# A change to a kernel

A Trainium2 kernel in raw Bass. Each change is traced through the code before it is run; then its result is given, and at the end why.

## The inputs

From the reference program:

~~~python
D_MODEL = 2048
BATCH = 1
SEQ = 256
DEPTH = 1
EPS = 1e-6
SSD_WIDTH = D_MODEL // 2
SSD_HEAD_DIM = 64
SSD_HEADS = SSD_WIDTH // SSD_HEAD_DIM
SSD_GROUPS = 2
SSD_STATE = 128
SSD_CONV = 4
SSD_CHUNK = 128
ATT_WIDTH = D_MODEL - SSD_WIDTH
ATT_HEAD_DIM = 128
ATT_HEADS = ATT_WIDTH // ATT_HEAD_DIM
ATT_KV_HEADS = 4
IDX_HEADS = 16
IDX_HEAD_DIM = 64
IDX_TOPK_MAX = 256
Q_BLOCK = 128
D_FF = 4 * D_MODEL
MIX_WIDTH = SSD_WIDTH + ATT_WIDTH
DT_COL_SCALE = 0.1
N_Z = SSD_WIDTH
N_BC = SSD_GROUPS * SSD_STATE
CONV_CH = SSD_WIDTH + 2 * N_BC
N_DT = SSD_HEADS
N_Q = ATT_HEADS * ATT_HEAD_DIM
N_KV = ATT_KV_HEADS * ATT_HEAD_DIM
N_QI = IDX_HEADS * IDX_HEAD_DIM
N_KI = IDX_HEAD_DIM
N_WI = IDX_HEADS
IN_SIZES = (N_Z, CONV_CH, N_DT, N_Q, N_KV, N_KV, N_QI, N_KI, N_WI)
IN_WIDTH = N_Z + CONV_CH + N_DT + N_Q + 2 * N_KV + N_QI + N_KI + N_WI
NSA_HEADS = 8
NSA_KV_GROUPS = 2
NSA_HPG = NSA_HEADS // NSA_KV_GROUPS
NSA_HEAD_DIM = 128
NSA_WIDTH = NSA_HEADS * NSA_HEAD_DIM
def setup_inputs(seed=0):
    out = dict(first_inputs(seed))
    for name, value in second_inputs(seed + 1).items():
        if name != "x":
            out[name + "_2"] = value
    return out
def setup_inputs(seed=0):
    import zlib
    import numpy as np
    out = dict(_drawn_inputs(seed))
    spreads = {}
    factors = {'conv_b': 6.872,
     'g_ssd': 4.369,
     'g_q': 8.0,
     'g_k': 8.0,
     'g_kidx': 4.367,
     'g_mlp': 3.142,
     'ln1_w_2': 8.0,
     'cmp_pe_k_2': 114.632,
     'cmp_pe_v_2': 145.752,
     'cmp_w1_k_2': 2.863,
     'cmp_w2_k_2': 3.009,
     'gdn_norm_w_2': 23.385,
     'ln2_w_2': 17.614,
     'ln_f_w_2': 21.956,
     'rel_table_2': 20.045}
    for name, (base, spread) in spreads.items():
        noise = np.random.default_rng([zlib.crc32(name.encode()), seed]).standard_normal(out[name].shape)
        drawn = base * np.exp(spread * noise) if base else spread * noise
        out[name] = jnp.asarray(drawn.astype(out[name].dtype))
    for name, factor in factors.items():
        out[name] = (out[name] * factor).astype(out[name].dtype)
    return out
~~~

## The kernel

This version passes the check below. Parts that the changes do not touch are left out, as marked.

~~~python
from contextlib import ExitStack
import numpy as np
import concourse.bass as bass
from concourse import mybir
F32 = mybir.dt.float32
F32R = mybir.dt.float32r
ALU = mybir.AluOpType
ACT = mybir.ActivationFunctionType
AX_X = mybir.AxisListType.X
P = 128
D = 2048
S = 256
KD = D // P
FF = 4 * D
EPS = 1e-6
NEG = -1e30
PICKED = -3e38
SSD_W, SSD_HEADS, SSD_GROUPS = 1024, 16, 2
# ... lines 19 to 21 left out
IDX_HEADS, IDX_DIM, TOPK = 16, 64, 64
# ... lines 23 to 153 left out
def wide(ap, n):
    return ap.unsqueeze(2).to_broadcast([ap.shape[0], ap.shape[1], n])
def over(ap, n):
    return ap.unsqueeze(1).to_broadcast([ap.shape[0], n, ap.shape[1]])
# ... lines 158 to 185 left out
    add("w_vsvw", 0, 1)
    add("w_cmp1", 6, 1)
    add("w_vsvw", 1, 1)
    add("w_cmp1", 7, 1)
    add("w_vsvw", 2, 2)
    def merge(items):
        for kind, m, s in items:
            if kind == "gate":
                add("w_merge", KD * m + 2 * s, 2)
            else:
                add("w_papb", KD // 2 * m + s, 1)
    add("w_gdn0", 0, 12)
    add("w_gz0", 0, 4)
    merge(MERGE_EARLY)
    add("w_gdn1", 0, 12)
    add("w_gz1", 0, 4)
    merge(MERGE_BEFORE)
    merge(MERGE_BEHIND)
    add("w_o", 0, KD)
    mlp("w_up2", "w_down2")
    return order, turns
def unit_order(n_pieces, turns):
    units, n = [], 0
    while n < n_pieces:
        if n in turns:
            units += [(n, 0), (n + 1, 0), (n, 1), (n + 1, 1)]
            n += 2
        else:
            units += [(n, 0), (n, 1)]
            n += 1
    return units
def build(nc, t_in, x_out, bias_rows, x_kept):
    with ExitStack() as ctx:
        def sb(name, shape):
            return ctx.enter_context(nc.sbuf_tensor(name, shape, F32))
        def sb_r(name, shape):
            return ctx.enter_context(nc.sbuf_tensor(name, shape, F32R))
        def sem(name):
            return ctx.enter_context(nc.semaphore(name))
        ring = sb("weight_ring", [P, PIECES, PIECE])
        w_hi, w_lo = sb_r("w_hi", [P, UNITS, UNIT]), sb_r("w_lo", [P, UNITS, UNIT])
        with nc.sbuf_tensor("h", [P, 2, KD * S], F32R) as hn:
            pass
        plain = sb("h_plain", [P, 2, KD * S])
        mix = sb_r("mix", [P, 2, KD * S])
# ... lines 231 to 237 stand in the diff
        h_hi, h_lo, mix_hi, mix_lo = hn[:, 0, :], hn[:, 1, :], mix[:, 0, :], mix[:, 1, :]
        hn2, mix2, h2_hi, h2_lo, mix2_hi, mix2_lo = mix, hn, mix_hi, mix_lo, h_hi, h_lo
        def mat(name):
            i = MATS.index(name)
            return mats[:, i * P:(i + 1) * P]
        vec_at, at = {}, 0
        for name, w in VECS.items():
            vec_at[name] = at
            at += w
        def vec(name, i=0, n=1):
            return vecs[:, vec_at[name] + i:vec_at[name] + i + n]
        def places(at, *sizes):
            out = []
            for n in sizes:
                assert at + n <= ARENA
                out.append(arena[:, at:at + n])
                at += n
            return out, at
        (small, dt, adt, acum, tmp, ea, dstate), kept_1 = places(0, 66, 32, 32, 32, 32, 16, 16)
        (qiT, kiT, sq0, sq1, root_1, conv_acc_1, score0, score1, sel0, sel1, best, relu0, relu1, wi, pt0, pt1, st0,
         st1), at = places(kept_1, QI_T * S, 2 * S, 512, 512, 512, 512, P, S, P, S, 8, 512, 512, 32, 512, 512, 8, 8)
        score, sel_neg, relu_buf, sq_1 = [score0, score1], [sel0, sel1], [relu0, relu1], [sq0, sq1]
        hot_at = X_AT - (XBC_T + Z_T) * S - 2 * S - NSA_HEADS
        assert at <= hot_at
        hot = arena[0:REL_BUCKETS + 1, hot_at:hot_at + 2 * S]
        rel = arena[0:REL_BUCKETS + 1, hot_at + 2 * S:hot_at + 2 * S + NSA_HEADS]
        rows = arena[0:NSA_HEADS, X_AT - 2 * S:X_AT]
        qT, kT = arena[:, X_AT:X_AT + Q_T * S], arena[:, X_AT + Q_T * S:X_AT + (Q_T + K_T) * S]
        val = arena[:, X_AT + (Q_T + K_T) * S:ARENA]
        xbcT = arena[:, X_AT - XBC_T * S:X_AT]
        zT = arena[:, X_AT - (XBC_T + Z_T) * S:X_AT - XBC_T * S]
        dtwi = split(small, 2)
        (state_T, xdt0, xdt1, xds, b_tok, cb00, cb01, cb10, cb11, dec0, dec1, c_dec, ysq0, ysq1, gate_root), at = places(
            kept_1, 1024, 1024, 1024, 1024, 2 * P, P, P, P, P, 512, 512, 512, 512, 512, 512)
        assert at <= X_AT - (XBC_T + Z_T) * S
        xdt, cbT, dec, ysq = [xdt0, xdt1], [[cb00, cb01], [cb10, cb11]], [dec0, dec1], [[ysq0, ysq1], [dec0, dec1]]
        att_batches = [(0, 0), (0, 4), (1, 0), (1, 2), (1, 4), (1, 6)]
        (sqa, sqb, root_m, relu_a, relu_b, relu_c), at = places(0, 512, 512, S, 512, 512, 512)
        sq_m, relu_m = [sqa, sqb], [relu_a, relu_b, relu_c]
        sq_total, *sq_bufs = [arena[:, X_AT - 512 * n:X_AT - 512 * (n - 1)] for n in (1, 2, 3)]
        (bias, gdn_in0, gdn_z0, gab, gates, beta), keep2 = places(
            0, NSA_HEADS * S, 3 * HALF_HEADS * S, HALF_HEADS * S, 80, 48, 16)
        first_half_at = NSA_HEADS * S
        kv_raw = arena[:, first_half_at:first_half_at + 8 * S]
        bias3, gab3 = split(bias, NSA_HEADS), split(gab, 2)
# ... lines 283 to 307 left out
        for c in range(2):
            (xe,), _ = places(at + 768, 512)
            (wide_a, wide_b, e_, qk, kd, u, wt), at = places(at, 512, 512, 256, 512, 512, 512, 512)
            xe_bufs.append(xe)
            chain_bufs.append((wide_a, wide_b, e_, d_all[:, 256 * c:256 * c + 256],
                               *[[buf[:, 0:256], buf[:, 256:512]] for buf in (qk, kd, u, wt)]))
            tail_bufs.append((kd, wt))
        (gdn_in1, gdn_z1), _ = places(at, 3 * HALF_HEADS * S, HALF_HEADS * S)
        gdn_in, gdn_z = [gdn_in0, gdn_in1], [gdn_z0, gdn_z1]
        merged = arena[:, first_half_at:first_half_at + KD * S]
        lent = arena[:, hot_at:hot_at + 2 * S], sqd, plain[:, 1, 14 * S:16 * S]
        conv_accs = [[tile(lent[n], 0), tile(acc, 0), tile(acc, 1)] for n, acc in enumerate(
            (conv_acc_1, conv_acc_2, conv_acc_3))]
        z_bufs = [[tile(buf, 1), tile(buf, 0)] for buf in lent]
        gates_beta = arena[:, keep2 - 64:keep2]
        conv_tmp_3 = arena[:, 1536:2048]
        def tail_bank(half, c):
            return psum[3 + 2 * c if half else 7][:, :]
        def of_half(ap, half):
            return split(ap, 2)[:, :, HALF_HEADS * half:HALF_HEADS * half + HALF_HEADS]
        spare = [plain[:, m, at * S:(at + 2) * S] for m in range(2) for at in (12, 14)]
        proj_bufs = [arena[:, 1024:1536], arena[:, keep2:keep2 + 512]]
        def gate_buf(m, s):
            if m == 0 and s < 4:
                return spare[s], None
            if m == 0:
                return (conv_acc_3, conv_tmp_3)[s % 2], (0, s - 2) if s >= 6 else None
            if s < 2:
                return (conv_acc_3, conv_tmp_3)[s], (0, s + 6)
            return (conv_acc_3, conv_tmp_3, chain_bufs[0][0])[s % 3], (1, s - 3) if s > 2 else None
        def proj_buf(m, s):
            return proj_bufs[s % 2] if m else pair(merged, s)
        kidt, ki, gabT = conv_acc_1[:, 0:S], conv_acc_1[0:IDX_DIM, S:2 * S], conv_acc_2[0:104, 0:S]
        ki_raw, dtwi_raw, dtwiT = kidt[0:IDX_DIM, :], kidt[0:IDX_DIM + 32, :], kidt[IDX_DIM:IDX_DIM + 33, :]
        (x_tok0, x_tok1, ln_rows, tok_sq0, tok_sq1, tok_ss, tok_sum), _ = places(2816, D, D, D, BLOCK, BLOCK, 8, 2)
        x_tok, tok_sq = [x_tok0, x_tok1], [tok_sq0, tok_sq1]
        def block_of(c, n):
            return x_tok[c][:, BLOCK * n:BLOCK * (n + 1)]
        def delta_views(half, chain):
            qkv = gdn_in[half]
            nq, nk, nv = [qkv[:, m * 1024 + 512 * chain:m * 1024 + 512 * chain + 512] for m in range(3)]
            return nq, nk, nv, HALF_HEADS * half + 2 * chain
        order, turns = weight_order(t_in)
        unit_of = unit_order(len(order), turns)
        split_end = [0] * len(order)
# ... lines 353 to 359 stand in the diff
        piece_loaded = [sem(f"piece_loaded{i}") for i in range(PIECES)]
        unit_hi, unit_lo, unit_used = sem("unit_hi_made"), sem("unit_lo_made"), sem("unit_used")
        bank_read = [sem(f"gemm_bank_read{i}") for i in range(3)]
        norm_summed = sem("norm_summed")
        norm_root, norm_rstd = sem("norm_root"), sem("norm_rstd")
        norm_scaled, norm_hi, norm_lo = sem("norm_scaled"), sem("norm_hi"), sem("norm_lo")
        res_squared, res_gathered = sem("residual_squared"), sem("residual_gathered")
        head_squared, head_summed = sem("head_squared"), sem("head_summed")
        head_root, head_inv, ki_rooted = sem("head_root"), sem("head_inverse"), sem("ki_rooted")
        rows_summed, rows_copied, rows_written = sem("bias_rows_summed"), sem("bias_rows_copied"), sem("bias_rows_written")
        score_dotted, score_relu, score_added = sem("score_dotted"), sem("score_relu"), sem("score_added")
        select_steps = sem("select_steps")
        dec_pe, dec_dve, dec_act = sem("decay_sums"), sem("decay_vector"), sem("decay_scalar")
        gdec_pe, gdec_dve, gdec_act = sem("gdn_decay_sums"), sem("gdn_decay_vector"), sem("gdn_decay_scalar")
        att_pe, att_dve, att_act = [[sem(f"att{c}_{n}") for c in range(2)] for n in ("pe", "dve", "act")]
        conv_near, conv_taps, conv_silu_done = sem("conv_near_taps"), sem("conv_far_taps"), sem("conv_silu")
        conv_halved, conv_tanh, z_tanh, gate_tanh = sem("conv_halved"), sem("conv_tanh"), sem("z_tanh"), sem("nsa_gates_tanh")
        x_back, x_saved, cmp2_loaded, grid_loaded, out_written = (
            sem("x_back"), sem("x_saved"), sem("w_cmp2_loaded"), sem("bias_grid_loaded"), sem("out_written"))
        prep_pe, prep_dve, prep_act = sem("ssd_prep_pe"), sem("ssd_prep_dve"), sem("ssd_prep_act")
        out_pe, out_dve, out_act = [[sem(f"ssd_out{c}_{n}") for c in range(2)] for n in ("pe", "dve", "act")]
        gate_pe, gate_dve, gate_act = sem("ssd_gate_pe"), sem("ssd_gate_dve"), sem("ssd_gate_act")
        up_scaled, up_squared, up_hi, up_lo = sem("up_scaled"), sem("up_squared"), sem("up_hi"), sem("up_lo")
        xg_hi, xg_lo = sem("gained_x_hi"), sem("gained_x_lo")
        gate_sigmoid, pads_cleared = sem("nsa_gates"), sem("pads_cleared")
        blk_added, blk_hi, blk_lo = sem("blocks_added"), sem("blocks_hi"), sem("blocks_lo")
        cmp_pe, cmp_dve, cmp_act = sem("compress_pe"), sem("compress_dve"), sem("compress_act")
        pc_logits, pc_exp, pc_dve = sem("compressed_logits"), sem("compressed_exp"), sem("compressed_dve")
        nsa_pe, nsa_dve, nsa_act = [[sem(f"nsa{c}_{n}") for c in range(2)] for n in ("pe", "dve", "act")]
        vec_squared, vec_summed, k_rooted = sem("vectors_squared"), sem("vectors_summed"), sem("k_root")
        k_folded, q_summed = sem("k_norm_folded"), sem("q_sums_copied")
        q_added = [sem(f"q_squares_added{c}") for c in range(2)]
        tail_pe, tail_dve, tail_act = [[sem(f"delta_out{c}_{n}") for c in range(2)] for n in ("pe", "dve", "act")]
        delta_pe, delta_dve, delta_act = [[sem(f"delta{c}_{n}") for c in range(2)] for n in ("pe", "dve", "act")]
        lifted, res_half = sem("bank_half_lifted"), sem("residual_half")
        small_turned, small_copied = sem("small_turned"), sem("small_copied")
        small_scaled, rstd_row, kv_scaled = sem("small_scaled"), sem("rstd_row"), sem("kv_scaled")
        head_scaled, z_silu = sem("head_scaled"), sem("z_silu")
        merge_tanh, merge_mult, merge_gated = sem("merge_tanh"), sem("merge_multiplied"), sem("merge_gated")
        merged_hi, merged_lo = sem("merged_hi"), sem("merged_lo")
        tok_turned, tok_copied = sem("x_turned"), sem("x_turned_copied")
        down_made, down_added = sem("down_first_tokens_made"), sem("down_added")
        back_turned, back_added = sem("down_turned_back"), sem("down_added_to_x")
        tok_squared, tok_gained, ln_loaded = sem("tokens_squared"), sem("tokens_gained"), sem("ln_rows_loaded")
# ... lines 404 to 409 left out
        def _(e):
# ... lines 411 to 512 left out
            e.wait_ge(ones_set, 3)
# ... lines 514 to 568 left out
            def attention(c):
                A = ATT
                yield from rounds(3 * c)
                for it, (qb, h0) in enumerate(att_batches[c::2]):
                    nk, nh = P * (qb + 1), 4 // (qb + 1)
                    bank = [psum[3 + 2 * c + (it + n) % 2] for n in range(3)]
                    if it == 0:
# ... lines 576 to 578 left out
                        e.wait_ge(head_root, 7)
# ... lines 580 to 638 left out
            def ssd_output(c):
# ... lines 640 to 644 left out
                for q4 in range(4):
                    for j in range(4):
                        h = 4 * q4 + j
                        done = e.matmul(x_bank[:, j * P:(j + 1) * P],
                                        adt[:, 16 * c + h:16 * c + h + 1].to_broadcast([P, P]), mat("upto"), start=True,
# ... lines 650 to 927 left out
            def delta_rule(half, c):
# ... lines 929 to 938 left out
                for p in range(2):
# ... lines 940 to 949 left out
                    for j in range(2):
                        c0 = 8 * p + h0 + j
                        done = e.matmul(bank_a[:, heads[j]], graw[:, c0:c0 + 1].to_broadcast([P, P]), mat("upto64"),
# ... lines 953 to 1033 left out
            def delta_out(half, c):
# ... lines 1035 to 1041 left out
                if half:
                    e.wait_ge(q_summed, 1)
                    h0 = HALF_HEADS + 2 * c
                    for j in range(2):
                        for p in range(2):
                            c0, at = 8 * p + h0 + j, j * S + p * P
                            e.matmul(tail_bank(half, c)[:, at:at + P], q_sum[:, c0:c0 + 1].to_broadcast([P, P]),
# ... lines 1049 to 1065 left out
        def _(e):
# ... lines 1067 to 1120 left out
            def norm(i, gain, root, hi, lo):
                e.wait_ge(norm_root, 2 * i + 1)
                e.reciprocal(root, root).then_inc(norm_rstd, 1)
# ... lines 1124 to 1137 left out
                e.tensor_tensor(tile(xT, t), tile(xT, t), bank[:, 0:S], ALU.add).then_inc(res_half, 1)
                n_res += 1
                e.wait_ge(res_half, n_res)
                e.tensor_tensor(tile(xT, t), tile(xT, t), bank[:, S:2 * S], ALU.add).then_inc(read, 1)
            n_xg = 0
            def gained(t, gain, dst):
                nonlocal n_xg
                e.wait_ge(xg_hi, n_xg + 1)
                e.scalar_tensor_tensor(out=tile(dst[:, 1, :], t), in0=tile(xT, t), scalar=vec(gain, t),
                                       in1=tile(dst[:, 0, :], t).bitcast(F32), op0=ALU.mult,
                                       op1=ALU.subtract).then_inc(xg_lo, 1)
                n_xg += 1
            e.wait_ge(ones_set, 3)
            split_to(1)
            e.wait_ge(vecs_loaded, 16)
            for t in range(KD):
                if t % 4 == 0:
                    e.wait_ge(x_loaded[t // 4], 16)
                gained(t, "g_mix", mix)
                if t % 4 == 3 and t < 8:
                    split_to(t // 2 + 1)
            column_pair(qiT)
            e.memset(kiT, 0.0).then_inc(select_steps, 1)
            def to_rows(dst, rows_n):
                def evacuate(t, bank, read):
                    e.wait_ge(lifted, LIFTS[use])
                    e.tensor_tensor(dst, dst, bank[0:rows_n, 0:S], ALU.add).then_inc(read, 1)
                return evacuate
            drain(one_after_another(project(6, 2, to_tiles(qiT[:, 2 * S:])), project(1, 2, to_rows(dtwi_raw, 96))),
                  one_after_another(rounds(6), norm(0, "g_mix", root_1[:, 0:S], h_hi, h_lo)))
            bank_done(e, USE["kidt"])
            e.tensor_tensor(ki, ki_raw, root_1[0:IDX_DIM, 0:S], ALU.mult).then_inc(ki_rooted, 1)
            e.wait_ge(params_loaded, 48)
            def small_to_tokens():
                yield from rounds(2)
                e.wait_ge(small_turned, 1)
                e.tensor_copy(small, psum[5][:, 64:130]).then_inc(small_copied, 1)
                e.wait_ge(small_copied, 1)
                for c in range(2):
                    done = e.tensor_scalar(dtwi[:, c, 0:32], dtwi[:, c, 0:32], dtwi[:, c, 32:33], None, ALU.mult)
                done.then_inc(small_scaled, 1)
                e.wait_ge(small_scaled, 1)
                for c in range(2):
                    done = e.tensor_scalar(wi[:, 16 * c:16 * c + 16], dtwi[:, c, 16:32], dtwi[:, c, 32:33],
                                           float(IDX_HEADS) ** -0.5, ALU.mult, ALU.mult)
# ... lines 1183 to 1190 stand in the diff
                for half in range(2):
                    done = e.scalar_tensor_tensor(out=kiT[IDX_DIM * half:IDX_DIM * (half + 1), half * S:(half + 1) * S],
                                                  in0=ki, scalar=vec("g_ki")[p, :], in1=root_1[p, 0:S], op0=ALU.mult,
                                                  op1=ALU.mult)
                done.then_inc(head_scaled, 1)
# ... lines 1196 to 1203 stand in the diff
            def projections_1():
                yield from project(12, 2, to_tiles(arena[:, X_AT:]))
                yield from project_tokens(8)
            def scoring():
                yield from rounds(3)
                n_sel = 2
                for n in range(2 * QI_T):
                    t, qb = n // 2, n % 2
                    nk = P * (qb + 1)
                    e.wait_ge(score_relu, n + 1)
                    for j in range(2):
                        h = 2 * t + j
                        col, src = wi[:, 16 * qb + h:16 * qb + h + 1], relu_buf[n % 2][:, j * S:j * S + nk]
                        if h == 0:
                            e.wait_ge(select_steps, 2)
                            e.tensor_scalar(score[qb], src, col, None, ALU.mult).then_inc(score_added, 1)
                        else:
                            e.wait_ge(score_added, 2 * n + 1 if j else 2 * n - 2)
                            e.scalar_tensor_tensor(out=score[qb], in0=src, scalar=col, in1=score[qb], op0=ALU.mult,
                                                   op1=ALU.add).then_inc(score_added, 1)
                    yield
                for qb in range(2):
                    n = qb * P
                    e.wait_ge(score_added, 4 * QI_T)
                    e.tensor_tensor(score[qb][:, n:n + P], score[qb][:, n:n + P], mat("neg_before"),
                                    ALU.add).then_inc(select_steps, 1)
                    n_sel += 1
                    for i in range(TOPK // 8):
                        if i % 2 == 0:
                            yield
                        e.wait_ge(select_steps, n_sel)
                        e.max(best, score[qb]).then_inc(select_steps, 1)
                        e.wait_ge(select_steps, n_sel + 1)
                        e.match_replace(score[qb], best, score[qb], PICKED).then_inc(select_steps, 1)
                        n_sel += 2
                    e.wait_ge(select_steps, n_sel)
                    e.tensor_scalar(sel_neg[qb], score[qb], PICKED / 2, NEG, ALU.is_gt, ALU.mult).then_inc(select_steps, 1)
                    e.wait_ge(select_steps, n_sel + 1)
                    e.tensor_tensor(sel_neg[qb][:, n:n + P], sel_neg[qb][:, n:n + P], mat("neg_before"),
                                    ALU.add).then_inc(select_steps, 1)
                    n_sel += 2
                    yield
            def ssd_decays():
                V, A = DEC["dve"], DEC["act"]
                e.tensor_tensor(split(dt, 2), dtwi[:, :, 0:16], over(vec("dt_bias", 0, 16), 2), ALU.add).then_inc(dec_dve, 1)
# ... lines 1249 to 1261 left out
            def attention(c):
# ... lines 1263 to 1266 left out
                for it, (qb, h0) in enumerate(att_batches[c::2]):
# ... lines 1268 to 1278 left out
                    e.reciprocal(st[:, 4:4 + nh], st[:, 4:4 + nh]).then_inc(att_dve[c], 1)
# ... lines 1280 to 1376 left out
            def ssd_gate():
# ... lines 1378 to 1388 left out
                for g in range(2):
                    root = gate_root[:, g * S:(g + 1) * S]
                    e.wait_ge(gate_act, A[f"root{g}"])
                    e.reciprocal(root, root).then_inc(gate_dve, 1)
# ... lines 1393 to 1412 left out
            def relu_scaled(t):
# ... lines 1414 to 1416 left out
                if t % 2:
                    bank_done(e, use - 1)
                    bank_done(e, use)
                    if n_up % 32 == 0:
                        split_to(unit + UNITS)
                        e.wait_ge(norm_root, 2 + 2 * (n_up // 32))
                        e.reciprocal(root_m, root_m).then_inc(norm_rstd, 1)
# ... lines 1424 to 1451 left out
            def scaled_tokens(c):
# ... lines 1453 to 1456 left out
                e.reciprocal(tok_sum[:, c:c + 1], tok_sum[:, c:c + 1]).then_inc(tok_rstd, 1)
# ... lines 1458 to 1593 left out
            def compressed():
                e.wait_ge(grid_loaded, 16)
                for qb in range(2):
# ... lines 1597 to 1621 left out
                    e.reciprocal(s, s).then_inc(select_steps, 1)
# ... lines 1623 to 1629 left out
            def nsa(c):
# ... lines 1631 to 1634 left out
                for it in range(8):
# ... lines 1636 to 1647 left out
                    e.reciprocal(st[:, 2:4], st[:, 2:4]).then_inc(nsa_dve[c], 1)
# ... lines 1649 to 1695 left out
            def vector_norms(half):
# ... lines 1697 to 1699 left out
                e.reciprocal(inv, of_half(k_root, half)).then_inc(k_folded, 1)
# ... lines 1701 to 1806 left out
            def delta_out(half, c):
# ... lines 1808 to 1812 left out
                e.reciprocal(wide, wide).then_inc(tail_dve[c], 1)
# ... lines 1814 to 1841 left out
        def _(e):
# ... lines 1843 to 1891 left out
            def norm(i, gain, root, hi):
                e.wait_ge(norm_summed, 1 + 2 * i)
                e.activation(root, psum[7][:, 0:S], ACT.Sqrt, bias=eps[:, 0:1], scale=1.0 / D).then_inc(norm_root, 1)
                yield from rounds(1 if i == 0 else 3)
                for j in range(KD // 2):
                    e.wait_ge(norm_scaled, 8 * i + j + 1)
                    for k in (2 * j, 2 * j + 1):
                        done = e.activation(tile(hi, k), tile(xT, k), ACT.Copy, scale=vec(gain, k))
# ... lines 1900 to 1910 left out
            def project_gathered(per_use, gain=None, dst=None):
                nonlocal unit, use, n_gathered
                def finish(t, at_use):
                    bank_done(e, at_use)
                    if gain:
                        e.activation(tile(dst[:, 0, :], t), tile(xT, t), ACT.Copy, scale=vec(gain, t)).then_inc(xg_hi, 1)
                    if t % 2:
                        gather(t // 2)
                for t in range(KD):
                    for i in range(per_use):
                        split_to(unit + UNITS)
                        unit += 1
                        if i == per_use - 1:
                            if t > 0:
                                finish(t - 1, use - 1)
                            if t == KD - 1:
                                finish(t, use)
                            use += 1
                        yield
                n_gathered += 1
            e.dma_start(vecs[:, :], t_in["vecs"]).then_inc(vecs_loaded, 16)
            e.wait_ge(ones_set, 3)
            e.activation(root_1[:, 0:1], ones[:, 0:1], ACT.Copy, scale=1.0)
            e.wait_ge(first_loaded[0], 16)
            split_to(1)
            e.wait_ge(vecs_loaded, 16)
            for t in range(KD):
                if t % 4 == 0:
                    e.wait_ge(x_loaded[t // 4], 16)
                e.activation(tile(mix_hi, t), tile(xT, t), ACT.Copy, scale=vec("g_mix", t)).then_inc(xg_hi, 1)
                if t == 3:
                    e.wait_ge(first_loaded[1], 16)
                    split_to(2)
                elif t == 7:
                    split_to(4)
            for dst, name in ((hot, "hot"), (rel, "rel"), (mats[:, :], "mats")):
                e.dma_start(dst, t_in[name]).then_inc(params_loaded, 16)
            split_to(UNITS)
            gather(0)
            gather(1)
            def first_squares():
                for s in range(2, KD // 2):
                    gather(s)
                    if s % 2:
                        yield
            column_pair(qiT)
            drain(one_after_another(project(6, 2, qiT[:, 2 * S:]), project(1, 2, dtwi_raw)),
                  one_after_another(first_squares(), rounds(3), norm(0, "g_mix", root_1[:, 0:S], h_hi)))
            n_gathered += 1
            e.wait_ge(ki_rooted, 1)
            e.activation(sq_1[0][0:IDX_DIM, 0:S], ki, ACT.Square).then_inc(head_squared, 1)
# ... lines 1962 to 1968 stand in the diff
                    bank_done(e, USE["q"] + 2 * s - 2)
                    bank_done(e, USE["q"] + 2 * s - 1)
                    if s >= 2:
                        e.wait_ge(head_summed, s - 1)
                    e.activation(sq_1[s % 2], pair(arena[:, X_AT:], s - 1), ACT.Square).then_inc(head_squared, 1)
# ... lines 1974 to 1980 stand in the diff
            def bias_table():
                yield from rounds(3)
                e.wait_ge(rows_summed, 1)
                e.copy(rows, psum[7][0:NSA_HEADS, :]).then_inc(rows_copied, 1)
            def scoring():
                yield from rounds(3)
                for n in range(2 * QI_T):
                    nk = P * (n % 2 + 1)
                    e.wait_ge(score_dotted, n + 1)
                    if n >= 2:
                        e.wait_ge(score_added, 2 * n - 2)
                    e.activation(split(relu_buf[n % 2], 2)[:, :, 0:nk], split(psum[3 + n % 2][:, :], 2)[:, :, 0:nk], ACT.Relu,
                                 scale=float(IDX_DIM) ** -0.5).then_inc(score_relu, 1)
                    yield
            def ssd_decays():
                A, V = DEC["act"], DEC["dve"]
                e.wait_ge(dec_dve, V["biased"])
                e.activation(tmp, dt, ACT.Abs).then_inc(dec_act, 1)
                e.wait_ge(dec_act, A["abs"])
                e.activation(tmp, tmp, ACT.Exp, scale=-1.0).then_inc(dec_act, 1)
                e.activation(ea, vec("a_log", 0, 16), ACT.Exp).then_inc(dec_act, 1)
                e.wait_ge(dec_act, A["exp"])
                e.activation(tmp, tmp, ACT.Ln, bias=ones[:, 0:1]).then_inc(dec_act, 1)
                yield
            e.wait_ge(vecs_loaded, 16)
            drain(projections_1(), head_norms(), scoring(), one_after_another(rounds(2), ssd_decays()), bias_table())
            def attention(c):
                A, V, W = ATT["act"], ATT["dve"], ATT["pe"]
                pr, pt, st = relu_buf[c], (pt0, pt1)[c], (st0, st1)[c]
                for it, (qb, h0) in enumerate(att_batches[c::2]):
                    nk, nh = P * (qb + 1), 4 // (qb + 1)
                    bank = [psum[3 + 2 * c + (it + n) % 2] for n in range(3)]
                    yield from rounds(3 * c + 1 if it == 0 else 1)
                    e.wait_ge(att_dve[c], 5 * it + V["top"])
                    if it == 0 and c == 0:
                        e.wait_ge(dec_dve, DEC["dve"]["last"])
                        e.activation(dstate, dstate, ACT.Exp).then_inc(dec_act, 1)
                    for j in range(nh):
                        done = e.activation(pr[:, j * nk:(j + 1) * nk], pr[:, j * nk:(j + 1) * nk], ACT.Exp,
                                            bias=st[:, j:j + 1], scale=1.0, accum_out=st[:, 4 + j:5 + j])
                    done.then_inc(att_act[c], 1)
                    yield from rounds(3)
                    e.wait_ge(att_pe[c], 3 * it + W["turned"])
                    e.copy(pt, bank[1][:, :]).then_inc(att_act[c], 1)
                    yield from rounds(2)
# ... lines 2026 to 2029 left out
            def z_half_tanh(stage, z, j, at_use):
# ... lines 2031 to 2036 left out
                e.activation(z_bufs[stage][j % 2], tile(z, j), ACT.Tanh, scale=0.5).then_inc(z_tanh, 1)
# ... lines 2038 to 2086 left out
            def ssd_gate():
# ... lines 2088 to 2094 left out
                for g in range(2):
                    e.wait_ge(gate_pe, g + 1)
                    e.activation(gate_root[:, g * S:(g + 1) * S], psum[6 + g][:, 0:S], ACT.Sqrt, bias=eps[:, 0:1],
                                 scale=1.0 / (SSD_W // SSD_GROUPS)).then_inc(gate_act, 1)
# ... lines 2099 to 2108 left out
            def up_tile(t, hid):
# ... lines 2110 to 2115 left out
                if t % 2:
                    if n_up % 32 == 0:
                        split_to(unit + UNITS)
                        e.wait_ge(norm_summed, 2 + 2 * (n_up // 32))
                        e.activation(root_m, psum[7][:, 0:S], ACT.Sqrt, bias=eps[:, 0:1], scale=1.0 / D).then_inc(norm_root, 1)
# ... lines 2121 to 2145 left out
            def gained_pair(s):
                e.wait_ge(back_added, s + 1)
                for t in (2 * s, 2 * s + 1):
                    e.activation(tile(mix2[:, 0, :], t), tile(xT, t), ACT.Copy, scale=vec("ln1", t)).then_inc(xg_hi, 1)
# ... lines 2150 to 2180 left out
            def gate_tanhs():
                e.wait_ge(small_copied, 3)
                e.activation(split(gates, 2), gab3[:, :, 0:24], ACT.Tanh, scale=0.5).then_inc(gate_tanh, 1)
                e.activation(split(beta, 2), gab3[:, :, 32:40], ACT.Tanh, scale=0.5).then_inc(gate_tanh, 1)
# ... lines 2185 to 2200 left out
            def gdn_decays_1():
# ... lines 2202 to 2205 left out
                e.activation(gtmp, gtmp, ACT.Exp, scale=-1.0).then_inc(gdec_act, 1)
                e.activation(ea2, vec("a_log2", 0, 8), ACT.Exp).then_inc(gdec_act, 1)
                e.wait_ge(gdec_act, A["exp"])
                e.activation(gtmp, gtmp, ACT.Ln, bias=ones[:, 0:1]).then_inc(gdec_act, 1)
# ... lines 2210 to 2267 left out
            def nsa(c):
                V, W = NSA["dve"], NSA["pe"]
                pr, pt, st = (np0, np1)[c], (npt0, npt1)[c], (nst0, nst1)[c]
                for it in range(8):
# ... lines 2272 to 2276 left out
                    for br in range(2):
                        done = e.activation(pr3[:, br, :], pr3[:, br, :], ACT.Exp, bias=st[:, br:br + 1], scale=1.0,
# ... lines 2279 to 2289 left out
            def merged_split(*pairs):
                for s in pairs:
                    e.wait_ge(merge_gated, s + 1)
                    e.activation(pair(h2_hi, s), pair(merged, s), ACT.Copy, scale=0.5).then_inc(merged_hi, 1)
            def tanhs(at_use, m, s):
# ... lines 2295 to 2297 left out
                e.activation(gate, gate, ACT.Tanh, scale=0.5).then_inc(merge_tanh, 1)
# ... lines 2299 to 2338 left out
            def vector_norms(half):
                for n in range(4):
# ... lines 2341 to 2344 left out
                    e.activation(vec_sq[1 if half else m][c],
                                 gdn_in[half][:, 1024 * m + 512 * c:1024 * m + 512 * c + 512], ACT.Square,
                                 scale=1.0 if m else P * EPS ** 0.5).then_inc(vec_squared, 1)
# ... lines 2348 to 2355 left out
                e.activation(of_half(k_root, half), of_half(psum[7][:, 16:32], half), ACT.Sqrt, bias=eps[:, 0:1],
                             scale=1.0).then_inc(k_rooted, 1)
# ... lines 2358 to 2364 left out
            def delta_rule(half, c):
# ... lines 2366 to 2372 left out
                for p in range(2):
# ... lines 2374 to 2394 left out
                    for j in range(2):
                        c0, q = 8 * p + h0 + j, slice(j * P, (j + 1) * P)
                        done = e.activation(u[p][:, q], bank_a[:, q], ACT.Copy, scale=beta_k[:, c0:c0 + 1])
                    done.then_inc(delta_act[c], 1)
                    e.activation(w_t[p], bank_a[:, 256:512], ACT.Copy, scale=-1.0).then_inc(delta_act[c], 1)
                    yield
                o3 = split(nv_, 2)
                for ch in range(S // CHUNK):
                    if ch:
                        yield
                    if ch % 2:
                        p = ch // 2
                        e.wait_ge(delta_pe[c], b_pe + W[f"o{p}"])
                        e.copy(o3[:, :, p * P:(p + 1) * P], split(bank_a[:, 0:256], 2)).then_inc(delta_act[c], 1)
                    yield
            def delta_out(half, c):
                sq, wide = tail_bufs[c]
                nv_, h0 = delta_views(half, c)[2:]
                yield from rounds(0 if half else 2 * c + 3)
                e.wait_ge(delta_act[c], half * len(DELTA["act"]) + DELTA["act"]["o1"])
                e.activation(sq, nv_, ACT.Square).then_inc(tail_act[c], 1)
                yield
                e.wait_ge(tail_pe[c], half + 1)
                e.activation(wide, tail_bank(half, c), ACT.Sqrt, bias=eps[:, 1:2], scale=1.0 / P).then_inc(tail_act[c], 1)
                yield from rounds(3 + c if half else 3)
                at = (8 + h0) * S
                if half:
                    e.wait_ge(merge_mult, 4)
                e.wait_ge(tail_dve[c], 4 * half + 3)
                e.copy(mix2_hi[:, at:at + 2 * S], wide).then_inc(tail_act[c], 1)
                yield
            def delta_chain(c):
                return one_after_another(delta_rule(0, c), together(delta_out(0, c), delta_rule(1, c)), delta_out(1, c))
            drain(delta_chain(0), delta_chain(1), one_after_another(rounds(NORM_TURNS[1]), vector_norms(1)),
                  one_after_another(gdn_projections(1), merge(MERGE_BEFORE)))
            drain(merge(MERGE_BEHIND))
            merged_split(7)
            drain(project_gathered(2, "ln2", mix2))
            mlp(1, hn2)
            for c in range(2):
                squares(D // BLOCK - 1, c)
                e.wait_ge(tok_summed, c + 1)
                e.activation(tok_sum[:, c:c + 1], tok_sum[:, c:c + 1], ACT.Sqrt, bias=eps[:, 0:1],
                             scale=1.0 / D).then_inc(tok_root, 1)
                e.wait_ge(tok_rstd, c + 1)
                e.wait_ge(tok_gained, 6)
                for n in range(2):
                    e.activation(block_of(c, n), block_of(c, n), ACT.Copy, scale=tok_sum[:, c:c + 1]).then_inc(y_act, 1)
            e.wait_ge(y_act, 4)
            e.dma_start(x_out[:, D + BLOCK:D + 2 * BLOCK], block_of(1, 1)).then_inc(out_written, 16)
            assert unit == made == UNIT_AT["end"] and use == USE["end"]
        @block.gpsimd
# ... lines 2447 to 2452 stand in the diff
                    e.wait_ge(res_squared, 8 * n + s + 1)
                    if s > 1:
                        e.wait_ge(res_gathered, FOLDED * n + s - 1)
                    e.tensor_tensor(sq_total, sq_total, sq_bufs[s % 2], ALU.add).then_inc(res_gathered, 1)
                e.wait_ge(res_gathered, FOLDED * n + 7)
                e.tensor_tensor(sq_total[:, 0:S], sq_total[:, 0:S], sq_total[:, S:2 * S],
                                ALU.add).then_inc(res_gathered, 1)
            n_conv = 0
            def halve_convolutions():
                for name, n in (("conv_w", 60), ("conv_w2", 96)):
                    e.tensor_scalar(vec(name, 0, n), vec(name, 0, n), 0.5, None, ALU.mult).then_inc(conv_halved, 1)
                e.wait_ge(conv_halved, 2)
            def near_taps(stage, dst, name, tiles, accs, t_buf, first, with_bias=None):
                nonlocal n_conv
                for i in range(12):
                    t, src, a, tmp = first + i, tile(dst, i), accs[i % 3], tile(t_buf, i % 2)
                    bank_done(e, USE[stage] + i)
                    if n_conv >= 3:
                        e.wait_ge(conv_silu_done, n_conv - 2)
                    if with_bias:
                        e.tensor_scalar(a, src, vec(name, 3 * tiles + t), vec(with_bias, t), ALU.mult,
                                        ALU.add).then_inc(conv_near, 1)
                    else:
                        e.tensor_scalar(a, src, vec(name, 3 * tiles + t), None, ALU.mult).then_inc(conv_near, 1)
                    e.tensor_scalar(tmp[:, 1:S], src[:, 0:S - 1], vec(name, 2 * tiles + t), None,
                                    ALU.mult).then_inc(conv_near, 1)
                    e.wait_ge(conv_near, 3 * n_conv + 2)
                    e.tensor_tensor(a[:, 1:S], a[:, 1:S], tmp[:, 1:S], ALU.add).then_inc(conv_near, 1)
                    n_conv += 1
            def normed(i, root):
                e.wait_ge(norm_rstd, 2 * i + 1)
                for j in range(KD // 2):
                    e.tensor_tensor(split(pair(xT, j), 2), split(pair(xT, j), 2), over(root, 2),
                                    ALU.mult).then_inc(norm_scaled, 1)
            gather(0)
            normed(0, root_1[:, 0:S])
            e.wait_ge(rows_copied, 1)
# ... lines 2490 to 2495 stand in the diff
            e.dma_start(xT, t_in["x"]).then_inc(x_back, 16)
            gather(1)
            gather(2)
            e.wait_ge(back_added, 8)
            e.dma_start(x_kept, xT).then_inc(x_saved, 16)
            e.wait_ge(x_saved, 16)
            normed(1, root_2[:, 0:S])
            for t in range(8):
                bank_done(e, USE["kv"] + t)
                e.wait_ge(norm_lo, 8 + 4 + t // 2 + 1)
                e.tensor_tensor(arena[:, X_AT + (8 + t) * S:X_AT + (9 + t) * S], tile(kv_raw, t), root_2[:, 0:S],
                                ALU.mult).then_inc(kv_scaled, 1)
            e.wait_ge(up_lo, 32)
            e.wait_ge(rows_written, 16)
            e.dma_start(bias3, grid).then_inc(grid_loaded, 16)
            e.dma_start(w_cmp2, t_in["w_cmp2"]).then_inc(cmp2_loaded, 16)
            near_taps("gdn0", gdn_in0, "conv_w2", 24, conv_accs[1], sqc, 0)
            near_taps("gdn1", gdn_in1, "conv_w2", 24, conv_accs[2], arena[:, 1536:2048], 12)
            for c in range(2):
                e.wait_ge(tail_act[c], 1)
                e.tensor_tensor(tail_bufs[c][0], tail_bufs[c][0], vec_sq[0][c], ALU.add).then_inc(q_added[c], 1)
            for c in range(2):
                e.wait_ge(tail_dve[c], 8)
                e.wait_ge(nsa_pe[c], 32)
            e.wait_ge(x_saved, 16)
            e.dma_start(xT, x_kept).then_inc(x_back, 16)
            gather(3)
            e.wait_ge(merged_lo, 8)
            e.dma_start(ln_rows, t_in["ln_f_rows"]).then_inc(ln_loaded, 16)
        @block.sync
        def _(e):
            def load_x(n):
                part = slice(n * KD * S // 4, (n + 1) * KD * S // 4)
                e.dma_start(xT[:, part], t_in["x"][:, part]).then_inc(x_loaded[n], 16)
            e.dma_start(ring[:, 0, 0:UNIT], order[0][:, 0:UNIT]).then_inc(first_loaded[0], 16)
            load_x(0)
            e.dma_start(ring[:, 1, 0:UNIT], order[1][:, 0:UNIT]).then_inc(first_loaded[1], 16)
            load_x(1)
            for n in range(2):
                e.dma_start(ring[:, n, UNIT:PIECE], order[n][:, UNIT:PIECE]).then_inc(piece_loaded[n], 16)
            load_x(2)
            load_x(3)
            for n, piece in enumerate(order):
                if n < 2:
                    continue
# ... lines 2541 to 2650 left out
~~~

## The check

Each version is built for the chip and then run in the instruction-level simulator with its race detector on. The run must end, and the outputs must be finite and agree with the reference within bounds. A version can fail by a data race, a semaphore race, a deadlock, NaN or inf, wrong values, a read of memory that it has not written, or a refusal by the build. The simulator fills memory that was never written with NaN and refuses most reads of bytes that still belong to an earlier tile.

## Change 1, to the kernel above

~~~diff
--- before.py
+++ after.py
@@ -231,7 +231,7 @@
         mats = sb("const_mats", [P, len(MATS) * P])
         ones = sb("ones", [P, P])
         vecs = sb("vecs", [P, sum(VECS.values())])
-        eps = sb("eps", [P, 2])
+        eps = sb("eps", [P, 3])
         arena = sb("arena", [P, ARENA])
         psum = [ctx.enter_context(nc.psum_tensor(f"bank{i}", [P, 512], F32)) for i in range(8)]
         xT = arena[:, X_AT:ARENA]
@@ -353,7 +353,7 @@
         for u, (p, _) in enumerate(unit_of):
             split_end[p] = u + 1
         assert len(unit_of) == UNIT_AT["end"]
-        ones_set = sem("ones_set")
+        ones_set, half_set = sem("ones_set"), sem("minus_half_set")
         vecs_loaded, params_loaded = sem("vecs_loaded"), sem("params_loaded")
         x_loaded = [sem(f"x_loaded{i}") for i in range(4)]
         first_loaded = [sem(f"first_half_loaded{i}") for i in range(2)]
@@ -1183,8 +1183,6 @@
                 done.then_inc(select_steps, 1)
             def head_norms():
                 yield from rounds(1)
-                e.wait_ge(head_root, 1)
-                e.reciprocal(root_1[:, 0:S], root_1[:, 0:S]).then_inc(head_inv, 1)
                 e.wait_ge(head_inv, 1)
                 e.wait_ge(select_steps, 1)
                 p = slice(0, IDX_DIM)
@@ -1196,8 +1194,6 @@
                 for s in range(1, 7):
                     yield from rounds(4)
                     dst, gain = (pair(qT, s - 1), vec("g_q")) if s < 5 else (pair(kT, s - 5), vec("g_k"))
-                    e.wait_ge(head_root, s + 1)
-                    e.reciprocal(root_1, root_1).then_inc(head_inv, 1)
                     e.wait_ge(head_inv, s + 1)
                     e.scalar_tensor_tensor(out=dst, in0=dst, scalar=gain, in1=root_1, op0=ALU.mult,
                                            op1=ALU.mult).then_inc(head_scaled, 1)
@@ -1962,7 +1958,7 @@
             def head_norms():
                 yield from rounds(1)
                 e.wait_ge(head_summed, 1)
-                e.activation(root_1[:, 0:S], psum[6][:, 0:S], ACT.Sqrt, bias=eps[:, 0:1],
+                e.activation(root_1[:, 0:S], psum[6][:, 0:S], ACT.Identity, bias=eps[:, 0:1],
                              scale=1.0 / IDX_DIM).then_inc(head_root, 1)
                 for s in range(1, 7):
                     yield from rounds(2)
@@ -1974,7 +1970,7 @@
                     yield from rounds(2)
                     e.wait_ge(head_summed, s + 1)
                     e.wait_ge(head_scaled, s)
-                    e.activation(root_1, psum[6][:, :], ACT.Sqrt, bias=eps[:, 0:1], scale=1.0 / P).then_inc(head_root, 1)
+                    e.activation(root_1, psum[6][:, :], ACT.Identity, bias=eps[:, 0:1], scale=1.0 / P).then_inc(head_root, 1)
             def projections_1():
                 yield from project(12, 2, arena[:, X_AT:])
                 yield from project_tokens(8, val)
@@ -2447,6 +2443,7 @@
         def _(e):
             e.memset(ones[:, :], 1.0).then_inc(ones_set, 1)
             e.memset(eps[:, 1:2], EPS * P * EPS).then_inc(ones_set, 1)
+            e.memset(eps[:, 2:3], -0.5).then_inc(half_set, 1)
             e.memset(eps[:, 0:1], EPS).then_inc(ones_set, 1)
             def gather(n):
                 for s in range(1, 8):
@@ -2490,6 +2487,11 @@
             e.dma_start(bias_spread, rows.unsqueeze(1).to_broadcast([NSA_HEADS, P, 2 * S])).then_inc(rows_written, 16)
             e.wait_ge(vecs_loaded, 16)
             halve_convolutions()
+            e.wait_ge(half_set, 1)
+            for s in range(7):
+                n = S if s == 0 else 2 * S
+                e.wait_ge(head_root, s + 1)
+                e.tensor_tensor(root_1[:, 0:n], root_1[:, 0:n], eps[:, 2:3].to_broadcast([P, n]), ALU.pow).then_inc(head_inv, 1)
             near_taps("xbc", xbcT, "conv_w", XBC_T, conv_accs[0], sq0, 0, "conv_b")
             for c in range(2):
                 e.wait_ge(att_pe[c], 9)
~~~

### Trace

1. Hunks in order.
   - `eps` grows from [P, 2] to [P, 3].
   - Semaphore `half_set` is new.
   - Vector `head_norms` loses the `head_root, 1` wait and its reciprocal on `root_1[:, 0:S]`, keeping `head_inv, 1`.
   - The Vector loop s=1..6 loses the `head_root, s + 1` wait and its reciprocal.
   - Scalar `head_norms` writes `root_1` with Identity instead of Sqrt, twice (reading psum[6]).
   - GpSimd sets `eps[:, 2:3]` to -0.5 and increments `half_set`.
   - GpSimd gets a loop s=0..6 between `halve_convolutions()` and `near_taps("xbc", ...)`. It waits `head_root, s + 1`, raises `root_1` to -0.5, and increments `head_inv`.

2. Constants and space. `eps` grows by 4 bytes per partition, which is small. `ones_set` still gets three increments, the last on `eps[:, 0:1]`, so `wait_ge(ones_set, 3)` keeps its meaning. Column 2 is written by the memset and ordered by `e.wait_ge(half_set, 1)` before the loop reads it. This closes.

3. Arithmetic. Sqrt(scale*x + eps) followed by a reciprocal equals (scale*x + eps)^(-0.5). Identity computes scale*x + bias, and the argument is at least EPS, so the power is finite. For s=0, n = S = 256; for s=1..6, n = 512. These are the widths Scalar writes. Values close.

4. Operand legality. `root_1` is in the arena and `eps` is in SBUF, so GpSimd touches no PSUM. The broadcast second operand is [P, n] against [P, n]. The Trainium skill does not say whether GpSimd's tensor_tensor takes `ALU.pow`; that leaves a small doubt about the build.

5. Race on `root_1`. Scalar writes slot s after `wait_ge(head_scaled, s)`. GpSimd reads after `head_root` reaches s+1. Vector reads after `head_inv` reaches s+1. Scalar's next write needs `head_scaled` s+1, which follows Vector's read. For s=0 the counts are 1, 1, 1; for s=3 they are 4, 4, 4; for s=6 they are 7, 7, 7. GpSimd's earlier `normed(0, root_1[:, 0:S])` precedes on the same queue. Scalar's first Identity comes after `ki_rooted` work. GpSimd's own reads in `normed` feed `norm_scaled`, which Scalar's norm waits up to 8 before passing. No open pair appears.

6. Position on the GpSimd queue. Before the loop come `gather(0)`, `normed(0, ...)`, `e.wait_ge(rows_copied, 1)`, the DMA of `bias_spread`, and `halve_convolutions()`. So the first `head_inv` increment cannot occur until `rows_copied` is 1. Question: who makes `rows_copied`, and can that engine get there while Vector waits on `head_inv, 1`?

7. Scalar side. `rows_copied` comes from `bias_table`: `yield from rounds(3)`, then `wait_ge(rows_summed, 1)`, then the copy. The generators are listed as `drain(projections_1(), head_norms(), scoring(), ..., bias_table())`. Counting turns from 0, `head_norms` issues `head_root` 1 at turn 1. After `yield from rounds(2)`, at turn 3, it runs `bank_done(e, USE["q"] + 0)` and `bank_done(e, USE["q"] + 1)`, then the Square of `pair(arena[:, X_AT:], 0)`. `bias_table` also acts at turn 3, but stands last in the list, so its copy is issued after both `bank_done` waits.

8. What `bank_done` of q+1 needs. Its body is left out. Its use before `Square` of the finished pair, and before `near_taps` reads finished tiles, shows that it waits for the evacuation. The evacuation ends on Vector: the printed evacuate forms end `e.tensor_tensor(..., ALU.add).then_inc(read, 1)`. Thus Scalar's turn 3 needs Vector to have added tile 1 of the q projection.

9. Vector side. `head_norms` yields one round, then at turn 1 executes `e.wait_ge(head_inv, 1)`. `projections_1` is `project(12, 2, ...)`. Its body is left out, but `project_gathered` yields once per unit, with `per_use` units per use. The head norms agree: s=6 squares tiles 10 and 11 at Scalar turn 1+2+20 = 23, exactly the last of 24 unit turns. At two units per use, turns 0 and 1 cover use q, and turns 2 and 3 cover use q+1. Tile q+1 therefore cannot be evacuated by Vector before turn 3, behind its blocked wait at turn 1.

10. Cycle. Vector at turn 1 waits for `head_inv` = 1. GpSimd, which alone now increments `head_inv`, waits for `rows_copied` = 1. Scalar, which alone increments `rows_copied`, waits at turn 3 for the bank of use q+1. That bank waits for Vector past turn 1. Each queue issues in order, so no engine can step over its wait. Semaphore values stand at `head_root` 1, `head_inv` 0, `rows_copied` 0.

11. Was this cycle absent before? The old Vector turn 1 waited on `head_root, 1`, which Scalar issues at its own turn 1, and then made `head_inv` itself. GpSimd's wait on `rows_copied` held up the table DMA and later work such as the convolutions, none of which Vector needed at turn 1. The new edge from GpSimd to Vector closes the loop.

12. Could the order inside `drain` save it? Its body is left out. Listed order is the natural reading; only if `bias_table` ran ahead of `head_norms` in turn 3, and Scalar's project step at turn 3 did not itself need Vector's progress, would the copy come out first.

13. Later trips and neighbours. If the first trip were passed, the remaining trips would chain one by one: Scalar's write s needs `head_scaled` s, Vector needs `head_inv`, and GpSimd needs `head_root`. `near_taps` would begin only after the seventh power. Its consumers for the SSD convolution come in later drains, as far as the printed lines show, so this adds delay rather than another visible cycle.

14. Weighing. The arithmetic, the bytes and the `root_1` handshakes close. `pow` on GpSimd is a minor doubt at build time. The cycle of step 10 holds on every schedule because it rests on queue order, with the unseen bodies of `project` and `drain` as the remaining uncertainty. The forecast is a deadlock at the first head norm, with Vector, GpSimd and Scalar waiting on one another.

Verdict before the run: it deadlocks (chance of passing: 20 in 100).

### Result

The version deadlocked.

~~~text
DeadlockException: Deadlock detected!
simulate(): machine quiescent with 11 timeline(s) still parked — deadlock:
  Core 0: DVE waits for PL, PL waits for ACT, ACT waits for DVE.
  Core 0: DVE is stuck at I-15932 (EventSemaphore, just before kernel.py:1190): head_inverse (Sem131) is 0 and must be >= 1. PL I-25363 (TensorTensor, kernel.py:2494) would add 1, but comes 4 instructions after I-25356, where PL is stuck; 6 more instructions would add to it.
  Core 0: PL is stuck at I-25356 (DMACopy, kernel.py:2487): bias_rows_copied (Sem134) is 0 and must be >= 1. ACT I-20830 (TensorCopy, kernel.py:1980) would add 1, but comes 12 instructions after I-20813, where ACT is stuck.
  Core 0: ACT is stuck at I-20813 (Activation, kernel.py:1994): decay_vector (Sem141) is 0 and must be >= 1. DVE I-15945 (TensorTensor, kernel.py:1244) would add 1, but comes 9 instructions after I-15932, where DVE is stuck; 4 more instructions would add to it.
  Core 0: PE is stuck at I-477 (EventSema
~~~

## Trying a fix

Step 10 found this cycle, though ACT parks earlier, at `decay_vector` 0 of 1. DVE needs `head_inverse` 1; PL needs `bias_rows_copied` 1. The first power must precede the `rows_copied` wait. The other six may follow, since Scalar's turn 3 precedes `head_root` 2 at turn 5. The message's PE line is cut.

~~~diff
--- before.py
+++ after.py
@@ -2484,13 +2484,14 @@
             gather(0)
             normed(0, root_1[:, 0:S])
+            e.wait_ge(half_set, 1)
+            e.wait_ge(head_root, 1)
+            e.tensor_tensor(root_1[:, 0:S], root_1[:, 0:S], eps[:, 2:3].to_broadcast([P, S]), ALU.pow).then_inc(head_inv, 1)
             e.wait_ge(rows_copied, 1)
             e.dma_start(bias_spread, rows.unsqueeze(1).to_broadcast([NSA_HEADS, P, 2 * S])).then_inc(rows_written, 16)
             e.wait_ge(vecs_loaded, 16)
             halve_convolutions()
-            e.wait_ge(half_set, 1)
-            for s in range(7):
-                n = S if s == 0 else 2 * S
+            for s in range(1, 7):
                 e.wait_ge(head_root, s + 1)
-                e.tensor_tensor(root_1[:, 0:n], root_1[:, 0:n], eps[:, 2:3].to_broadcast([P, n]), ALU.pow).then_inc(head_inv, 1)
+                e.tensor_tensor(root_1, root_1, eps[:, 2:3].to_broadcast([P, 2 * S]), ALU.pow).then_inc(head_inv, 1)
             near_taps("xbc", xbcT, "conv_w", XBC_T, conv_accs[0], sq0, 0, "conv_b")
             for c in range(2):
~~~

The first power now needs `half_set` and `head_root` 1 but no longer `rows_copied`, so Vector passes turn 1 and Scalar can reach the `rows` copy. Vector's next `head_inv` wait is at turn 5, after Scalar's copy at turn 3. `head_inv` still totals 7, and no space is added. The remaining risks are the turns of left-out generators, a later wait on GpSimd's delayed work, and the values of `ALU.pow`, which the deadlock hid; they weigh less than the closed cycle. Chance of passing: 85 in 100.

The patched version passed the check.

The run confirms that one power ahead of the `rows_copied` wait breaks the ring and that the check accepts `ALU.pow` in these lines; the patched version was not run on a chip. This is a cure. All seven powers stay on GpSimd. The `bias_spread` DMA now also stands behind the first power, and `near_taps` still stands behind all seven. The powers for `s` = 1 to 6 rest on the printed round counts, with the body of `drain` left out.

## Why change 1 failed

The deciding rule comes from the code and the message: a wait on an engine's in-order stream holds every later instruction there, and three such waits form a ring. Vector's wait for `head_inv` holds back its `dec_dve` increment at line 1244, Scalar's wait for that holds back the `rows` copy, and GpSimd's wait for `rows_copied` holds back the first power. Before the change Vector waited for `head_root, 1`, made after Scalar's `rounds(1)`, and made `head_inv` itself, so GpSimd's wait on `rows_copied` held nothing that Vector needed to pass its turn 1. The ring consists of real semaphore waits, so a chip would likely hang too (not run).

The trace in hindsight. Steps 6 and 11 decided it: GpSimd's `head_inv` sits behind `rows_copied`.

Step 10 is false in one edge: "waits at turn 3 for the bank of use q+1". Scalar is held in `ssd_decays` after `rounds(2)`, a generator that step 7 elided from its list. Step 12 is false where it offers an escape "only if `bias_table` ran ahead of `head_norms` in turn 3": the block after `rounds(2)` comes earlier, so that order would not help.

Steps 7 to 9 leaned on the left-out bodies of `bank_done`, `project` and `drain`. The patched version passes with `ALU.pow` on GpSimd, which settles step 4's doubt for the build and simulator, and its chain of powers supports steps 3, 5 and 13 there.

To carry over. When an instruction moves to another engine's queue, list every wait already ahead of its new place. Follow each wait's producer through all interleaved generators, in turn order, to see whether it needs the result of the moved instruction.
